# A change to a kernel

A Trainium2 kernel in Tile. Each change is traced through the code before it is run; then its result is given, and at the end why.

## The inputs

From the reference program:

~~~python
D_MODEL = 1024
BATCH = 1
SEQ = 256
DEPTH = 1
HEAD_DIM = 64
N_HEADS_MOBA = 8
N_HEADS_SB = 8
MOBA_WIDTH = N_HEADS_MOBA * HEAD_DIM
SB_WIDTH = N_HEADS_SB * HEAD_DIM
N_BRANCHES = 2
IN_WIDTH = 3 * MOBA_WIDTH + 3 * SB_WIDTH + N_BRANCHES * D_MODEL
MOBA_BLOCK = 256
MOBA_TOPK = 3
MOBA_Q_CHUNK = 16
SB_Q_BLOCK = 128
D_FF = 2816
CONV_WIDTH = 3
REL_BUCKETS = 32
REL_MAX_DIST = 128
NORM_EPS = 1e-6
NEG_INF = -1e30
DEPTH_2 = 2
GRID_W = 64
CTX_LEN = 256
EPS = 1e-6
A_WIDTH = D_MODEL // 2
A_CONV_W = 31
B_GROUPS = 4
B_WIDTH = D_MODEL // 2
B_GROUP_DIM = B_WIDTH // B_GROUPS
C_WIDTH = D_MODEL // 2
C_CONV_W = 3
N_Q_HEADS = (D_MODEL // 2) // HEAD_DIM
N_KV_HEADS = max(N_Q_HEADS // 4, 1)
Q_GROUP = N_Q_HEADS // N_KV_HEADS
ATT_WIDTH = N_Q_HEADS * HEAD_DIM
KV_WIDTH = N_KV_HEADS * HEAD_DIM
WINDOW = 128
BLOCK = 128
ROPE_BASE = 10000.0
NEG_INF_2 = -1e30
EVEN_IN = 3 * A_WIDTH + 2 * B_WIDTH
EVEN_MIX = A_WIDTH + B_WIDTH
ODD_MIX = C_WIDTH + ATT_WIDTH
def setup_inputs(seed=0):
    out = dict(first_inputs(seed))
    for name, value in second_inputs(seed + 1).items():
        if name != "x":
            out[name + "_2"] = value
    return out
def setup_inputs(seed=0):
    import zlib
    import numpy as np
    out = dict(_drawn_inputs(seed))
    spreads = {}
    factors = {'b_conv': 4.628,
     'ctx_2': 16.248,
     'c_ctx_2': 7.575,
     'e_norm_2': 8.0,
     'e_b_mod_2': 5.238,
     'e_a_conv_b_2': 8.0,
     'e_a_ln_g_2': 8.0,
     'e_a_ln_b_2': 8.0,
     'e_a_pw_b_2': 8.0,
     'o_norm_2': 7.673,
     'o_b_mod_2': 3.637,
     'o_sink_2': 8.0,
     'final_norm_2': 8.43}
    for name, (base, spread) in spreads.items():
        noise = np.random.default_rng([zlib.crc32(name.encode()), seed]).standard_normal(out[name].shape)
        drawn = base * np.exp(spread * noise) if base else spread * noise
        out[name] = __import__('jax').numpy.asarray(drawn.astype(out[name].dtype))
    for name, factor in factors.items():
        out[name] = (out[name] * factor).astype(out[name].dtype)
    return out
~~~

## The kernel

This version passes the check below. Parts that the changes do not touch are left out, as marked.

~~~python
import math
from contextlib import ExitStack, nullcontext
import numpy as np
import concourse.bass as bass
import concourse.tile as tile
from concourse import mybir
from concourse._compat import with_exitstack
F = mybir.dt.float32
R = mybir.dt.float32r
AF = mybir.ActivationFunctionType
ALU = mybir.AluOpType
PSUM = bass.MemoryType.PSUM
DRAM = bass.MemoryType.DRAM
T = 256
D = 1024
DFF = 2816
KW = {"schedule_with_timeline_sim": True}
NEG = -1e30
EPS = 1e-6
BIG = 13
FQ, FN = 2, (1, 0, 2, 2)
# ... lines 22 to 27 stand in the diff
EL = 132
CG = 1
F1 = 6
F2 = 8
OQ, ON = 3, (2, 0, 1, 2)
RLD, REL, HK = 0, 2, 3
def _bucket(n):
    n_f = np.maximum(n, 16).astype(np.float32)
    large = 16 + (np.log(n_f / np.float32(16)) / np.float32(math.log(8.0)) * np.float32(16)).astype(np.int32)
    return np.where(n < 16, n, np.minimum(large, 31))
def shape_constants():
    f = np.float32
    p = np.arange(128)
    eye = np.eye(128, dtype=f)
    tri = (p[:, None] >= p[None, :]).astype(f)
    ones = np.ones((128, 128), f)
    swap = np.zeros((128, 128), f)
    swap[p, p ^ 16] = 1.0
    stick = np.where(p[:, None] < p[None, :], 0.0, NEG).astype(f)
    z = np.zeros((128, 128), f)
    sel = np.zeros((128, 12), f)
    for j in range(8):
        sel[j::32, j] = 1.0
# ... lines 51 to 54 left out
    k_0 = np.concatenate([eye, sel, ones], axis=1).astype(f)
    k_a = np.concatenate([tri, stick, z, stick], axis=1).astype(f)
# ... lines 57 to 74 left out
    m1 = np.where(p[None, :] >= p[:, None], 0.0, NEG).astype(f)
    m0 = np.where(p[None, :] <= p[:, None], 0.0, NEG).astype(f)
    k_f = np.concatenate([m1, z, z, z, m0, z, z], axis=1).astype(f)
# ... lines 78 to 90 left out
def whole(ctx: ExitStack, tc: tile.TileContext, I, out):
    nc = tc.nc
    V, S, PE, G, Q = nc.vector, nc.scalar, nc.tensor, nc.gpsimd, nc.sync
    cp = ctx.enter_context(tc.tile_pool(name="cp", bufs=1))
    wp = ctx.enter_context(tc.tile_pool(name="wp", bufs=4))
    bp = ctx.enter_context(tc.tile_pool(name="bp", bufs=BIG))
    xp = ctx.enter_context(tc.tile_pool(name="xp", bufs=4))
    tp = ctx.enter_context(tc.tile_pool(name="tp", bufs=6))
    up = ctx.enter_context(tc.tile_pool(name="up", bufs=2))
    sp = ctx.enter_context(tc.tile_pool(name="sp", bufs=8))
    mm = ctx.enter_context(tc.tile_pool(name="mm", bufs=3, space=PSUM))
    at = ctx.enter_context(tc.tile_pool(name="at", bufs=4, space=PSUM))
# ... lines 103 to 105 left out
    def nm(s):
        uid[0] += 1
        return f"{s}_{uid[0]}"
    def big(shape, dt=F, s="b"):
        return bp.tile(shape, dt, tag="b4", name=nm(s))
    def tmp(shape, dt=F, s="t"):
        return tp.tile(shape, dt, tag="t2", name=nm(s))
    def tmp3(shape, s="t3", dt=F):
        return tp.tile(shape, dt, tag="t3", name=nm(s), bufs=4)
    def tmpw(shape, s):
        return tp.tile(shape, F, tag="ws", name=nm(s), bufs=3)
# ... lines 117 to 119 left out
    def bank(s="ps"):
        if wide[0]:
            wide[1] += 1
            if wide[1] % 2:
                return abank(s)
        return mm.tile([128, 512], F, tag="mm", name=nm(s))
    def abank(s="pa"):
        return at.tile([128, 512], F, tag="at", name=nm(s))
    def two(ap):
        return ap.rearrange("p (a b) -> p a b", a=2)
# ... lines 130 to 145 left out
    def vtrans(key, tl, n):
        ps = abank()
# ... lines 148 to 155 left out
    eye, sel, ones = k0[:, 0:128], k0[:, 128:140], k0[:, 140:268]
# ... lines 157 to 159 left out
    def tokens(src, s):
        t = [big([128, D], s=s) for _ in range(2)]
# ... lines 162 to 167 left out
        raw = wp.tile([128, 2048], F, tag="raw", name=nm("raw"), bufs=5)
# ... lines 169 to 171 left out
    def split(v, k, c, after=None):
        h = wp.tile([128, k, c], R, tag="wh", name=nm("wh"))
        l = wp.tile([128, k, c], R, tag="wl", name=nm("wl"))
        S.copy(h, v)
        with tc.issue_after(after) if after else nullcontext():
            last[0] = V.tensor_tensor(l, v, h.bitcast(F), op=ALU.subtract).ins
        return h, l
    def split_to(src, hv, lv):
        S.copy(hv, src)
        V.tensor_tensor(lv, src, hv.bitcast(F), op=ALU.subtract)
    def parts(k, s, new=big):
        nt = -(-k // 4)
        return Parts([new([128, 4, 256], R, s + "h") for _ in range(nt)],
                     [new([128, 4, 256], R, s + "l") for _ in range(nt)], 4)
    def stream(s):
        return parts(8, s, lambda shape, dt, s: xp.tile(shape, dt, tag="x", name=nm(s)))
# ... lines 188 to 193 left out
    def silu_cols(cols_ap, n, dsts):
        th = small(n, "th")
        S.activation(th, cols_ap, AF.Tanh, scale=0.5)
        V.scalar_tensor_tensor(th, th, 1.0, cols_ap, op0=ALU.add, op1=ALU.mult)
        for i, d in enumerate(dsts):
            V.tensor_scalar(d, th[:, 8 * i : 8 * i + 8], 0.5, None, op0=ALU.mult)
    ps = abank()
# ... lines 201 to 204 left out
    def flush():
        while pending:
            pending.pop(0)()
    def mod_done(dst, cps, kind, bname, g, i0, n):
# ... lines 209 to 211 left out
        if kind == "sc":
            V.scalar_tensor_tensor(dst, cps, 1.0, bc, op0=ALU.add, op1=ALU.add)
            gc = col(g, i0 % 8, n)
            V.tensor_tensor(dst, dst, gc.rearrange("p (n t) -> p n t", t=2) if n > 1 else gc, op=ALU.mult)
        else:
            V.tensor_tensor(dst, cps, bc, op=ALU.add)
# ... lines 218 to 221 left out
    for w, cz, off, b, kind, g, outs in (
# ... lines 223 to 232 left out
        ts = [cp.tile([128, 8], F, tag=nm("mc"), name=nm("mc")) for _ in outs]
        for i in range(4):
            todo.append((w, cz, off, i, b, kind, g, outs, ts))
    n_todo = len(todo)
    loaded, mod_ps = [], [None]
    def mod_load():
        spec = todo.pop(0)
        o0 = spec[2] + 256 * spec[3]
        loaded.append((spec, load(spec[0][:, o0 : o0 + 256], 8, 256)))
    def mod_mul():
        (w, cz, off, i, b, kind, g, outs, ts), raw = loaded.pop(0)
        if i == 0:
            mod_ps[0] = sm.tile([128, 512], F, tag="sm", name=nm("psm"))
        ps = mod_ps[0]
        for k in range(2):
            for q in range(4):
                PE.matmul(ps[32 * q : 32 * q + 32, 0:256], cz[:, 4 * k + q, 6 - 2 * i : 38 - 2 * i], raw[:, 4 * k + q, :],
                          start=i + k == 0, stop=i + k == 4, tile_position=(0, 32 * q), skip_group_check=True)
# ... lines 251 to 253 left out
        S.copy(ms, ps[:, 0:256])
        def finish():
            pc = abank("pmc")
            for t in range(2):
                PE.matmul(pc[:, 8 * t : 8 * t + 8], ms[:, 128 * t : 128 * t + 128], sel[:, 0:8],
                          start=t == 0, stop=True, skip_group_check=True)
            cps = pc[:, 0:16].rearrange("p (t n s) -> p n t s", t=2, s=2)
            for j, o in enumerate(outs):
                mod_done(ts[j], cps[:, :, :, j], kind, b, g, off // 128, 8)
                cols[o] = ts[j]
        pending.append(finish)
    def fill(n, limit=99):
        for _ in range(n):
            flush()
            if loaded:
                mod_mul()
            if todo and n_todo - len(todo) < limit:
                mod_load()
    def quarter():
        flush()
        mod_mul()
    def need(name):
        flush()
        while name not in cols:
            fill(1)
            flush()
    def transposed(xin, xT):
        for k2 in range(4):
            ps = abank()
            for j in range(2):
                for a in range(2):
                    k = 2 * k2 + j
                    PE.transpose(ps[:, 256 * j + 128 * a : 256 * j + 128 * a + 128],
                                 xin[a][:, 128 * k : 128 * k + 128], eye)
            if k2 % 2:
                S.copy(xT[:, 2 * k2 : 2 * k2 + 2, :], two(ps))
            else:
                V.tensor_copy(xT[:, 2 * k2 : 2 * k2 + 2, :], two(ps))
    def rstd_tokens(xin):
        ss = small(2, "ss")
        for a in range(2):
            junk = big([128, D], s="junk")
            S.activation(junk, xin[a], AF.Square, accum_out=ss[:, a : a + 1])
        V.tensor_scalar(ss, ss, 1.0 / D, EPS, op0=ALU.mult, op1=ALU.add)
# ... lines 298 to 300 left out
    class Sums:
        def __init__(self, n, m=1):
            self.ps = abank()
            self.n, self.m = n, m
            self.i = [0] * m
            self.late = []
            self.part = None
        def later(self, sl, w=0):
            self.late.append((sl, w))
        def catch_up(self):
            for sl, w in self.late:
                self.add(sl, w)
            self.late = []
        def add(self, sl, w=0):
            i = self.i[w]
            g = i % 4
            PE.matmul(self.ps[32 * g : 32 * g + 32, 256 * w : 256 * w + 256], ones[:, 0:32], sl,
                      start=w == 0 and i < 4, stop=i >= self.n - 4, tile_position=(0, 32 * g),
                      skip_group_check=True)
            self.i[w] += 1
        def collect(self):
            self.catch_up()
            w = 256 * self.m
            self.part = part = tmp([128, 512], s="part")
            S.copy(part[:, :w], self.ps[:, :w])
        def result(self, s):
            if not self.part:
                self.collect()
            part = self.part
            ps = abank()
            for t in range(2 * self.m):
                PE.matmul(ps[:, t : t + 1], part[:, 128 * t : 128 * t + 128], sel[:, s : s + 1],
                          start=t == 0, stop=True, skip_group_check=True)
            return ps[:, 0 : 2 * self.m]
    def plain_squares(c, xT, sums):
        sq = tmp([128, 256], s="sq")
        S.activation(sq, xT[:, c], AF.Square)
        sums.later(sq)
    def rstd_of(mean_sq, n=2):
        ve = small(n, "ve")
        V.tensor_scalar(ve, mean_sq, EPS, None, op0=ALU.add)
        r = small(n, "rstd")
        G.tensor_tensor(r, ve, nhalf[:, 0:n], op=ALU.pow)
        return r
    def spread(r):
        ps = abank()
        dg = tmp([128, 2, 128], s="dg")
        V.tensor_tensor(dg, eye[:, None, :].to_broadcast([128, 2, 128]), r[:, :, None].to_broadcast([128, 2, 128]),
                        op=ALU.mult)
        PE.matmul(ps[:, 0:256], ones, dg.rearrange("p a b -> p (a b)"), start=True, stop=True)
        return ps[:, 0:256]
    def modulated(xT, rb, A, B, X, ks=range(8)):
        us = {}
        def low(k):
            newest[0] = V.scalar_tensor_tensor(X.l(k), us[k], B[:, k : k + 1], X.h(k).bitcast(F), op0=ALU.add,
                                               op1=ALU.subtract).ins
        for k in ks:
            u = us[k] = tmp([128, 256], s="um")
            V.scalar_tensor_tensor(u, xT[:, k], A[:, k : k + 1], rb, op0=ALU.mult, op1=ALU.mult)
            S.activation(X.h(k), u, AF.Identity, bias=B[:, k : k + 1])
# ... lines 361 to 363 left out
    def mac_b(dst, h, l, c, X, k, kk, first, last):
        wh, wl = h[:, kk, c : c + 128], l[:, kk, c : c + 128]
        PE.matmul(dst, wh, X.h(k), start=first, stop=False, skip_group_check=True)
        PE.matmul(dst, wh, X.l(k), start=False, stop=False, skip_group_check=True)
        PE.matmul(dst, wl, X.h(k), start=False, stop=last, skip_group_check=True)
    def run(gen, n=9999):
        for _ in range(n):
            if next(gen, 1) == 1:
                return
    def gen_b(src, nk, Xs, evac, hook=None, prime=False, first=0):
        ncol = src.shape[1]
        wid = min(512 if nk == 4 else 256, ncol)
        kc = min(nk, 8)
        ns = len(Xs)
        for c in range(0, ncol, wid):
            raws = [(k0_, min(kc, nk - k0_)) for k0_ in range(0, nk, kc)]
            pss = None
            for k0_, kn in raws:
                rv = load(src[128 * k0_ : 128 * (k0_ + kn), c : c + wid], kn, wid)
                per = min(1024 // kc, wid)
                if pss is None:
                    pss = [bank() for _ in range(wid // 128 * ns // 2)]
                if prime and c == 0:
                    hls = [split(rv[:, :, s0 : s0 + per], kn, per) for s0 in range(0, wid, per)]
                    yield
                    for kk in range(kn):
                        for ct, (h, l) in enumerate(hls):
                            mac_b(pss[0][:, 256 * ct : 256 * ct + 256], h, l, 0, Xs[0], kk, kk,
                                  kk == 0 and ct == 0, kk == nk - 1)
                        if kk < kn - 1:
                            yield
                    evac(1, pss[0])
                    yield
                    continue
                for s0 in range(0, wid, per):
                    h, l = split(rv[:, :, s0 : s0 + per], kn, per)
                    for j in range(per // 128):
                        ct = s0 // 128 + j
                        for n in range(kn):
                            kk = (n + first) % kn
                            k = k0_ + kk
                            for i, X in enumerate(Xs):
                                u = ct * ns + i
                                dst = pss[u // 2][:, 256 * (u % 2) : 256 * (u % 2) + 256]
                                mac_b(dst, h, l, 128 * j, X, k, kk, k0_ + n == 0 and u % 2 == 0, k0_ + n == nk - 1)
                            if n < kn - 1:
                                yield
                        if k0_ + kn == nk and (ns == 2 or ct % 2 == 1):
                            evac(c // 128 + ct, pss[(ct * ns + ns - 1) // 2])
                        yield
                if hook:
                    hook()
    def proj_b(*a, **kw):
        run(gen_b(*a, **kw))
    def gen_a(src, Xs, evac, hook=None):
        pss = [bank() for _ in range(2)] + [abank() for _ in range(2 * len(Xs) - 2)]
        for c in range(2):
            raw = load(src[512 * c : 512 * c + 512, :], 4, 512)
            for s in range(2):
                h, l = split(raw[:, 2 * s : 2 * s + 2, :], 2, 512)
                for kk in range(2):
                    mac_a(pss, Xs, h[:, kk], l[:, kk], 4 * c + 2 * s + kk)
                    yield
            if hook:
                hook()
        for i, p in enumerate(pss):
            evac(i, p)
    def proj_a(*a, **kw):
        run(gen_a(*a, **kw))
    def weave(gen, *acts):
        for n, *fs in acts:
            run(gen, n)
            for f in fs:
                f()
        run(gen)
    def mac_a(pss, Xs, wh, wl, k):
        for i, p in enumerate(pss):
            X, t0 = Xs[i // 2], 128 * (i % 2)
            xh, xl = X.h(k)[:, t0 : t0 + 128], X.l(k)[:, t0 : t0 + 128]
# ... lines 443 to 446 left out
    X = stream("xm")
    A_m = cp.tile([128, 8], F, tag="A_m", name="A_m")
    B_m = cp.tile([128, 8], F, tag="B_m", name="B_m")
    win = I["w_in"][0]
    v0, v1 = tmp([128, 128], s="v0"), tmp([128, 128], s="v1")
    def ada_load(k):
        res = []
        for i in range(2):
# ... lines 455 to 457 left out
            res.append(t)
        return res
    def ada_products(raws, early=False):
        ps = sm.tile([128, 512], F, tag="sm", name=nm("psm"))
        for k in range(4):
            for q in range(4):
                kk = 4 * (q % 2) + k
                PE.matmul(ps[32 * q : 32 * q + 32, 0:128], cz1[:, kk, 6:38], raws[q // 2][:, kk, :],
                          start=k == 0, stop=k == 3, tile_position=(0, 32 * q))
        ms = tmp([128, 128], s="msb")
        (V.tensor_copy if early else S.copy)(ms, ps[:, 0:128])
        return ms
    def ada_use(k, ms):
        ps = abank()
# ... lines 472 to 474 left out
        modulated(xT, rb, A_m, B_m, X, [k])
    def win_load(k):
        return load(win[128 * k : 128 * k + 128, 0:1536], 1, 1536)
    def win_qk(k):
        h, l = hl[k][0]
        dst = [acc_q[ct // 2][:, 256 * (ct % 2) : 256 * (ct % 2) + 256] for ct in range(8)]
        for ct in range(8):
            w = h[:, 0, 128 * ct : 128 * ct + 128]
            PE.matmul(dst[ct], w, X.h(k), start=k == 0 and ct % 2 == 0, stop=False, skip_group_check=True)
            PE.matmul(dst[ct], w, X.l(k), start=False, stop=False, skip_group_check=True)
        for ct in (0, 1, 4, 5, 2, 3, 6, 7):
            PE.matmul(dst[ct], l[:, 0, 128 * ct : 128 * ct + 128], X.h(k), start=False, stop=k == 7,
                      skip_group_check=True)
            if k == 7 and ct % 2 == 1:
                o, i = (qa if ct < 4 else ka_)[:, ct % 4 - 1 : ct % 4 + 1, :], two(acc_q[ct // 2])
                if ct < 4:
                    V.tensor_scalar(reverse(o), blocks(i), 0.125, None, op0=ALU.mult)
                else:
                    (V.tensor_copy if ct == 5 else S.copy)(o, i)
    def win_v(k):
        h, l = hl[k][1]
        mac_a(acc_v, [X], h[:, 0], l[:, 0], k)
# ... lines 497 to 503 left out
    def split_win(k, after=None):
# ... lines 505 to 516 left out
    rbp = spread(rx)
# ... lines 518 to 522 left out
    acc_q = [bank() for _ in range(3)] + [abank()]
    acc_v = [abank() for _ in range(2)]
    with tc.manual_schedule(engines={PE.engine, Q.engine}):
        for i in range(8):
            if i == 7:
                va = big([128, 2, 512], s="va")
                qa = big([128, 4, 256], s="qa")
                ka_ = big([128, 4, 256], s="ka")
# ... lines 531 to 541 left out
            if i == RLD:
                ka = tmpw([128, 512], "kap")
                Q.dma_start(ka, I["k_a"])
                tri, stick = ka[:, 0:128], ka[:, 128:512]
                kb = big([32, 768], s="kb")
                Q.dma_start(kb, I["k_b"])
                rl = tmp([8, 32], s="rl")
                Q.dma_start(rl, I["rel_bias"])
            if i == REL:
                ps = abank()
# ... lines 552 to 554 left out
                ps = abank()
                PE.matmul(ps[:8, :384], rlT, kb[:, 0:384], start=True, stop=True)
                bz = tmp([8, 384], s="bz")
                V.tensor_tensor(bz, ps[:8, :384], kb[:8, 384:768], op=ALU.add)
                dr = dp.tile([8, 384], F, tag="dr", name="dr")
                Q.dma_start(dr, bz)
            if i == HK:
                hk = [big([128, 4, 256], s="hk") for _ in range(2)]
# ... lines 563 to 566 left out
                vtrans(5, v1, n1)
                silu_cols(vT[5][:, 0:16], 16, [cz2[:, :, 6], cz2[:, :, 7]])
    for i in range(2):
        S.copy(va[:, i], acc_v[i])
    cT = cp.tile([128, 8, 256], F, tag="cT", name="cT")
    c_in = tokens(I["ctx_2"], "cin")
    rbc = cp.tile([128, 256], F, tag="rbc", name="rbc")
    def qk_proj(c0, scale, s):
        o = big([128, 4, 256], s=s)
        def ev(ct, ps):
            V.tensor_scalar(o[:, ct - 1 : ct + 1, :], two(ps), scale, None, op0=ALU.mult)
        return o, gen_b(win[:, c0 : c0 + 512], 8, [X], ev)
    def pv_pair(hp, v, pT, X_o, rev=False):
        ps = abank()
        for j in range(2):
            hc = 128 * hp + 64 * j
            PE.matmul(ps[64 * j : 64 * j + 64, 0:256], v[:, 0, hc : hc + 64], pT[:, j, 0:256],
                      start=True, stop=False, tile_position=(0, 64 * j), skip_group_check=True)
        for j in range(2):
            hc = 128 * hp + 64 * j
            PE.matmul(ps[64 * j : 64 * j + 64, 128:256], v[:, 1, hc : hc + 64], pT[:, j, 256:384],
                      start=False, stop=True, tile_position=(0, 64 * j), skip_group_check=True)
# ... lines 589 to 594 stand in the diff
            for j in range(2):
                p = slice(64 * j, 64 * j + 64)
                PE.matmul(qp[j][:, o : o + n], qa[p, hp, t : t + 128], ka_[p, hp, 0:n], start=first, stop=True,
                          tile_position=(64 * j, 0), skip_group_check=True)
        s = tmp3([128, 768], "s")
        m = small(4, "m")
        views = []
        for j in range(2):
            h = 2 * hp + j
            gh = hk[h // 4][:, h % 4, :]
            views.append((s[:, 384 * j : 384 * j + 128], qp[j][:, 0:128], gh[:, 128:256]))
            views.append((s[:, 384 * j + 128 : 384 * j + 384], qp[j][:, 128:384], gh))
        for i, (o, a, b) in enumerate(views):
            V.tensor_tensor_reduce(out=o, in0=a, in1=b, op0=ALU.add, op1=ALU.max, accum_out=m[:, i : i + 1],
                                   scale=1.0, scalar=-3e38)
        V.tensor_scalar(m, m, -1.0, None, op0=ALU.mult)
        den = small(4, "den")
        for i, (o, a, b) in enumerate(views):
            S.activation(o, o, AF.Exp, bias=m[:, i : i + 1], accum_out=den[:, i : i + 1])
        V.reciprocal(den, den)
        for i, (o, a, b) in enumerate(views):
            V.tensor_scalar(o, o, den[:, i : i + 1], None, op0=ALU.mult)
        return s
    def moba_2(hp, s):
        pT = tmp3([128, 2, 384], "pT")
        for j in range(2):
            ps = abank()
# ... lines 622 to 624 left out
            S.copy(pT[:, j], ps[:, 0:384])
        return pT
    def moba_3(hp, pT):
        pv_pair(hp, va, pT, XA, True)
    def steps(n, *stages):
        vals = [None] * n
        for i in range(n + len(stages) - 1):
            for d, f in enumerate(stages):
# ... lines 633 to 635 left out
    def load_quarters(n):
        def f():
            assert not loaded
            for _ in range(n):
                mod_load()
        return f
    def paced(gen, n):
        with tc.issue_after(last[0]):
            run(gen, n)
    def stages(*fs):
        vals = {}
        def at(d, i):
            def f():
                vals[i] = fs[d](i, vals[i]) if d else fs[d](i)
            return f
        return [lambda i, d=d: at(d, i) for d in range(len(fs))]
    vr = big([128, 4, 128], s="vr")
    vn = [vrows(vr[:, i], specs, i + 1) for i, specs in enumerate((
        [("b_conv", r128(I["b_conv"][0])), ("o_b", r128(I["o_b_mod_2"][0])),
         ("a_b", r128(I["e_a_conv_b_2"][0])), ("ln_g", r128(I["e_a_ln_g_2"][0])),
         ("ln_b", r128(I["e_a_ln_b_2"][0])), ("pw_b", r128(I["e_a_pw_b_2"][0])),
         ("c_w", I["o_c_conv_w_2"][0].rearrange("t (n p) -> (t n) p", p=128)),
         ("fin", r128(I["final_norm_2"]))],
        [("w_c0", r128(I["w_conv"][0, 0])), ("w_c1", r128(I["w_conv"][0, 1]))],
        [("w_c2", r128(I["w_conv"][0, 2]))],
        [("a_w", I["e_a_conv_w_2"][0].rearrange("t (n p) -> (t n) p", p=128))]))]
    def turn_vectors():
        for i in range(4):
# ... lines 664 to 728 stand in the diff
        need("sc_ec")
        XC = parts(8, "xc")
        modulated(cT, rbc, cols["sc_ec"], cols["sh_ec"], XC)
        valc = big([128, 4, 256], s="valc")
        def ev_valc(ct, ps):
            V.tensor_copy(valc[:, ct - 1 : ct + 1, :], two(ps))
        proj_b(ewin[:, 0:512], 8, [XC], ev_valc, hook=f3)
        run(conv_glu(XC, Uc, valc, 0, hook=f3))
        return XC, valc
    def conv_glu(X, U, val, i, hook=None, prime=False):
        c0 = 2 * i
        G.memset(U[:, c0 : c0 + 2, 0:15], 0.0)
        G.memset(U[:, c0 : c0 + 2, 271:286], 0.0)
        def ev(ct, ps):
            ct += c0
            t = tmp([128, 2, 256], s="ag")
            S.activation(t, two(ps), AF.Tanh, scale=0.5)
            V.scalar_tensor_tensor(U[:, ct - 1 : ct + 1, 15:271], t, 1.0, val[:, ct - 1 : ct + 1, :],
                                   op0=ALU.add, op1=ALU.mult)
        return gen_b(ewin[:, 512 + 256 * i : 768 + 256 * i], 8, [X], ev, hook=hook, prime=prime)
    def conv_taps(U, cv, cs=range(4)):
        for c in cs:
            acc = cv[:, c]
            V.tensor_scalar(acc, U[:, c, 0:256], col("a_w", c), col("a_b", c), op0=ALU.mult, op1=ALU.add)
            yield
            for t in range(1, 31):
                V.scalar_tensor_tensor(acc, U[:, c, t : t + 256], col("a_w", 4 * t + c), acc,
# ... lines 756 to 766 stand in the diff
            V.tensor_tensor(cc, cc, mean[:, None, :].to_broadcast([128, 2, 256]), op=ALU.subtract)
            sq = tmpw([128, 2, 256], "sq")
            S.activation(sq, cc, AF.Square)
            for j in range(2):
                sums.add(sq[:, j])
        rb = spread(rstd_of(sums.result(11)))
        for c in range(4):
            u = cv[:, c]
            V.tensor_tensor(u, u, rb, op=ALU.mult)
            S.activation(u, u, AF.Silu, scale=col("ln_g", c), bias=col("ln_b", c))
            split_to(u, LU.h(c), LU.l(c))
    wide[0] = True
    XM = parts(8, "mix")
    f3 = lambda: fill(1, 20 - FQ)
    ctaps = iter(())
    def mixed(cg):
        c0 = 256 * cg
        def tanh_to(t):
            return lambda ct, ps: S.activation(t, two(ps), AF.Tanh, scale=0.5)
        def ev_a(ct, ps):
            V.scalar_tensor_tensor(m, ta, 1.0, two(ps), op0=ALU.add, op1=ALU.mult)
        def ev_b(ct, ps):
            V.scalar_tensor_tensor(tb, tb, 1.0, two(ps), op0=ALU.add, op1=ALU.mult)
            V.tensor_tensor(tb, tb, m, op=ALU.add)
            split_to(tb, XM.hs(2 * cg, 2), XM.ls(2 * cg, 2))
        if cg < 2:
            ta = ga[:, 2 * cg : 2 * cg + 2, :]
        else:
            ta = tmp([128, 2, 256], s="ta")
            proj_b(win[:, 3072 + c0 : 3328 + c0], 8, [X], tanh_to(ta), hook=lambda: (paced(ctaps, 6), f3()))
# ... lines 797 to 799 left out
        proj_b(win[:, 4096 + c0 : 4352 + c0], 8, [X], tanh_to(tb), hook=lambda: (paced(ctaps, 6), f3()))
        proj_b(I["w_br_sb"][0][:, c0 : c0 + 256], 4, [XB], ev_b, hook=lambda: paced(ctaps, 6))
    for cg in range(4):
        mixed(cg)
        if cg == CG:
            XC, valc = ctx_in()
            cvc = big([128, 4, 256], s="cvc")
            ctaps = conv_taps(Uc, cvc, (0, 1))
    need("gt_m")
    def residual(xT, gate, sums, squares):
        def ev(ct, ps):
            sums.catch_up()
            for j in range(2):
                c = ct - 1 + j
                V.scalar_tensor_tensor(xT[:, c], ps[:, 256 * j : 256 * j + 256], gate[:, c : c + 1], xT[:, c],
                                       op0=ALU.mult, op1=ALU.add)
                squares(c, xT, sums)
        return ev
    sums = Sums(8)
    g = gen_b(I["w_out"][0], 8, [XM], residual(xT, cols["gt_m"], sums, plain_squares))
    weave(g, (FL[0], f3), (FL[1], f3), (FL[2], f3, flush), (FL[3], load_quarters(FQ)))
    glu = conv_glu(XC, Uc, valc, 1, prime=True)
    run(glu, 1)
    X = stream("xf")
    XH = parts(22, "hf")
    wup = I["w_up"][0]
    def conv3(c0, ps, dst):
        for j in range(2):
            c = c0 + j
            p = ps[:, 256 * j : 256 * j + 256]
            S.activation(dst[:, j], p, AF.Identity, scale=col("w_c2", c), bias=col("b_conv", c))
            V.scalar_tensor_tensor(dst[:, j, 1:], p[:, :-1], col("w_c1", c), dst[:, j, 1:],
                                   op0=ALU.mult, op1=ALU.add)
            V.scalar_tensor_tensor(dst[:, j, 2:], p[:, :-2], col("w_c0", c), dst[:, j, 2:],
                                   op0=ALU.mult, op1=ALU.add)
    def up_val(i, prime=False):
        val = tmp([128, 2, 256], s="val")
        return val, gen_b(wup[:, 256 * i : 256 * i + 256], 8, [X], lambda ct, ps: conv3(2 * i, ps, val), prime=prime)
    def up_gate(i, val, prime=False):
        def ev(ct, ps):
            gt = tmp([128, 2, 256], s="gate")
            conv3(22 + 2 * i, ps, gt)
            S.activation(gt, gt, AF.Gelu_apprx_tanh)
            V.tensor_tensor(gt, gt, val, op=ALU.mult)
            split_to(gt, XH.hs(2 * i, 2), XH.ls(2 * i, 2))
        return gen_b(wup[:, DFF + 256 * i : DFF + 256 * i + 256], 8, [X], ev, prime=prime,
                     hook=lambda: (paced(ctaps, 1), fill(1, 26)))
    val, g = up_val(0, True)
    engines = pe | {V.engine, S.engine}
    with tc.manual_schedule(engines=engines):
# ... lines 850 to 852 left out
        sums.collect()
        quarter()
        run(glu, FN[1])
        r = rstd_of(sums.result(10))
# ... lines 857 to 859 left out
        flush()
        rb = spread(r)
        run(glu, FN[3])
        modulated(xT, rb, cols["sc_f"], cols["sh_f"], X)
        gate = up_gate(0, val, True)
        run(gate, 1)
        for _ in range(8):
# ... lines 867 to 880 left out
    sums = Sums(8, 2)
    def both_squares(c, xT, sums):
        sq = tmp([128, 2, 256], s="sq")
        S.activation(sq[:, 0], xT[:, c], AF.Square)
        S.activation(sq[:, 1], xT[:, c], AF.Square, scale=col("g_final", c))
        for w in range(2):
            sums.later(sq[:, w], w)
    g = gen_b(I["w_down"][0], 22, [XH], residual(xT, cols["gt_f"], sums, both_squares), hook=lambda: paced(ctaps, 5))
    run(g, EL)
    for _ in range(EN):
# ... lines 891 to 894 left out
    valx = big([128, 4, 256], s="valx")
    ag_ = cp.tile([128, 8], F, tag="Ag", name="Ag")
    V.tensor_tensor(ag_, cols["sc_e"], col("g_final", 0, 8), op=ALU.mult)
    X = stream("xe")
    abh = tmp3([128, 2, 512], "abh", R)
    abl = tmp3([128, 2, 512], "abl", R)
    def fourier_weights(i):
        ps = abank()
        PE.matmul(ps, kd[:, 128 * i : 128 * i + 128], fw.rearrange("p g e -> p (g e)"), start=True, stop=True)
        split_to(ps, abh[:, i], abl[:, i])
    gx = gen_b(ewin[:, 0:512], 8, [X], lambda ct, ps: S.copy(valx[:, ct - 1 : ct + 1, :], two(ps)),
               hook=lambda: fill(1, 30), prime=True)
    ve = small(4, "ve")
    r12 = small(4, "r12")
    with tc.manual_schedule(engines=engines):
        run(gx, 1)
        flush()
        mod_mul()
        fourier_weights(0)
        sums.collect()
        flush()
        mod_mul()
        res = sums.result(10)
        V.tensor_scalar(ve[:, 0:2], res[:, 0:2], EPS, None, op0=ALU.add)
        V.scalar_tensor_tensor(ve[:, 2:4], ve[:, 0:2], EPS, res[:, 2:4], op0=ALU.mult, op1=ALU.add)
        G.tensor_tensor(r12, ve, nhalf, op=ALU.pow)
        fourier_weights(1)
        flush()
        if EN > 2:
            mod_mul()
        rb2 = spread(r12[:, 2:4])
        modulated(xT, rb2, ag_, cols["sh_e"], X, range(4))
        flush()
        modulated(xT, rb2, ag_, cols["sh_e"], X, range(4, 8))
    LC = parts(4, "lc")
    fh = tmp3([128, 2, 512], "fh", R)
    fo = tmp3([128, 2, 512], "fo", R)
    for k in range(2):
        kct = tmp([128, 512], s="kc")
        Q.dma_start(kct, I["k_c"][:, 512 * k : 512 * k + 512])
        split_to(kct, fh[:, k], fo[:, k])
    wide[0] = False
    run(gx)
    for i in range(2):
        if i == XP:
            XC = parts(8, "xc")
            modulated(cT, rbc, cols["sc_ec"], cols["sh_ec"], XC)
        run(conv_glu(X, Ux, valx, i, lambda: fill(1, 32)))
    cvx = big([128, 4, 256], s="cvx")
    xtaps = conv_taps(Ux, cvx)
    def silu_gate(c0):
        sg = [big([128, 2, 512], s="sg") for _ in range(2)]
        def ev(ct, ps):
            o = sg[ct // 2][:, ct % 2]
            S.activation(o, ps, AF.Silu)
        proj_b(ewin[:, c0 : c0 + 512], 8, [X, XC], ev, hook=lambda: (paced(xtaps, 14), fill(1, 36)))
# ... lines 951 to 955 left out
    bvh = [big([128, 2, 512], R, s="bvh") for _ in range(2)]
    bvl = [big([128, 2, 512], R, s="bvl") for _ in range(2)]
    proj_a(ewin[:, 1536:2048], [XC, X], lambda i, ps: split_to(ps, bvh[1 - i // 2][:, i % 2], bvl[1 - i // 2][:, i % 2]),
           hook=lambda: (paced(xtaps, 14), fill(1, 36)))
    if LNP == 1:
        layer_norm(cvc, LC)
    YC, Y = (Parts([None, big([128, 4, 256], R, s + "h")], [None, big([128, 4, 256], R, s + "l")], 4)
# ... lines 963 to 965 left out
    def fourier_1(i):
        s, g = units[i]
        ps = bank()
# ... lines 969 to 973 left out
        ph = tmp([128, 512], R, "ph")
        pl = tmp([128, 512], R, "pl")
        split_to(ps, ph, pl)
# ... lines 977 to 979 left out
    def fourier_2(i, v):
        s, g = units[i]
        ph, pl = v
        if g % 2 == 0:
            yps[0] = abank()
        d = yps[0][:, 256 * (g % 2) : 256 * (g % 2) + 256]
        for j in range(2):
            ah, al = abh[:, j, 128 * g : 128 * g + 128], abl[:, j, 128 * g : 128 * g + 128]
            xh, xl = ph[:, 256 * j : 256 * j + 256], pl[:, 256 * j : 256 * j + 256]
            PE.matmul(d, ah, xh, start=g % 2 == 0 and j == 0, stop=False, skip_group_check=True)
            PE.matmul(d, ah, xl, start=False, stop=False, skip_group_check=True)
            PE.matmul(d, al, xh, start=False, stop=j == 1, skip_group_check=True)
        if g % 2:
            P = (Y, YC)[s]
            t = tmp([128, 2, 256], s="yb")
            V.tensor_tensor(t, two(yps[0]), sgb[g // 2][:, :, 256 * s : 256 * s + 256], op=ALU.mult)
            split_to(t, P.hs(3 + g, 2), P.ls(3 + g, 2))
    fourier = steps(8, fourier_1, fourier_2)
    def own(P, s):
        P.hi[0], P.lo[0] = big([128, 4, 256], R, s + "h"), big([128, 4, 256], R, s + "l")
    def pointwise(L, P, s):
        def ev(ct, ps):
            t = tmp([128, 2, 256], s="ya")
            for j in range(2):
                c = ct - 1 + j
                V.scalar_tensor_tensor(t[:, j], ps[:, 256 * j : 256 * j + 256], col("pw_b", c),
                                       sga[c // 2][:, c % 2, 256 * s : 256 * s + 256], op0=ALU.add, op1=ALU.mult)
            split_to(t, P.hs(ct - 1, 2), P.ls(ct - 1, 2))
        proj_b(I["e_a_pw_w_2"][0], 4, [L], ev)
    run(fourier, 5)
    fill(1, 36)
# ... lines 1011 to 1014 left out
    LX = parts(4, "lx")
    layer_norm(cvx, LX)
    rb1 = spread(r12[:, 0:2])
# ... lines 1018 to 1020 left out
    sums_c = Sums(8)
    f4 = lambda: fill(1, 40 - OQ)
    weave(gen_b(I["e_w_out_2"][0], 8, [YC], residual(cT, cols["gt_ec"], sums_c, plain_squares)),
          (16, f4), (16, f4), (16, f4))
    own(Y, "y")
    XK = parts(8, "xk")
    sums_x = Sums(8)
    with tc.manual_schedule(engines=pe):
        pointwise(LX, Y, 0)
        g = gen_b(I["e_w_out_2"][0], 8, [Y], residual(xT, cols["gt_e"], sums_x, plain_squares), first=4)
        run(g, 2)
        sums_c.collect()
        run(g, 4)
        r = rstd_of(sums_c.result(10))
        run(g, 7)
        rb = spread(r)
        xk_part = lambda k: lambda: modulated(cT, rb, cols["sc_oc"], cols["sh_oc"], XK, range(k, k + 2))
        weave(g, (3, f4, xk_part(0)), (8, xk_part(2)), (8, f4, xk_part(4)), (8, xk_part(6)), (5, f4, flush),
              (3, load_quarters(OQ)))
    win = I["o_w_in_2"][0]
    rope = big([128, 640], s="rope")
    Q.dma_start(rope, I["k_e"])
    msk = big([128, 896], s="msk")
# ... lines 1044 to 1048 left out
    def roped(raw, dst, n):
        ps = abank()
# ... lines 1051 to 1057 left out
        V.tensor_tensor(dst, dst, t, op=ALU.add)
    def gen_perm(c0, evac):
        ps = None
        raws = [load(win[512 * half : 512 * half + 512, c0 : c0 + 512], 4, 512) for half in range(2)]
        for t in range(4):
            h = wp.tile([128, 8, 128], R, tag="wh", name=nm("wh"))
            l = wp.tile([128, 8, 128], R, tag="wl", name=nm("wl"))
            for half in range(2):
# ... lines 1066 to 1068 left out
                split_to(v, hv, lv)
# ... lines 1070 to 1078 left out
    def stacked(src, first, second):
        S.copy(first[0:64], src[0:64])
        V.tensor_tensor(first[64:128], src[0:64], first[0:64].bitcast(F), op=ALU.subtract)
        S.copy(second[64:128], src[64:128])
        V.tensor_tensor(second[0:64], src[64:128], second[64:128].bitcast(F), op=ALU.subtract)
    def doubled(src, first, second, low):
        S.copy(first[0:64], src[0:64])
        S.copy(second[64:128], src[64:128])
        S.copy(first[64:128], src[0:64])
        S.copy(second[0:64], src[64:128])
        V.tensor_tensor(low[0:64], src[0:64], first[0:64].bitcast(F), op=ALU.subtract)
        V.tensor_tensor(low[64:128], src[64:128], second[64:128].bitcast(F), op=ALU.subtract)
    def keys_values(Xk, s):
        c = slice(256 * s, 256 * s + 256)
        def ev(ct, ps):
            if s:
                doubled(ps[:, 0:256], kA[:, c], kB[:, c], kl[:, c])
            else:
                kr.append(tmp([128, 256], s="kr"))
                S.copy(kr[0], ps[:, 0:256])
            S.copy(vt[:, c], ps[:, 256:512])
# ... lines 1100 to 1105 left out
        ps = abank()
# ... lines 1107 to 1119 left out
    with tc.manual_schedule(engines=engines):
# ... lines 1121 to 1133 left out
        for _ in range(8):
# ... lines 1135 to 1141 left out
        S.activation(qr[t], ps, AF.Copy, scale=0.125)
# ... lines 1143 to 1147 left out
    def win_1(u):
        t, j, qt = u // 4, u // 2 % 2, u % 2
        h = t + 4 * j
        ps = abank()
        q = (qA, qB)[j][:, t, 128 * qt : 128 * qt + 128]
        PE.matmul(ps, q, (kA, kB)[j], start=True, stop=False)
# ... lines 1154 to 1157 left out
        V.tensor_tensor_reduce(out=s, in0=ps, in1=mk, op0=ALU.add, op1=ALU.max, accum_out=m,
                               scale=1.0, scalar=-3e38)
        V.tensor_scalar(m, m, sink[:, h : h + 1], -1.0, op0=ALU.max, op1=ALU.mult)
        den, es = small(1, "wd"), small(1, "we")
        S.activation(s, s, AF.Exp, bias=m, accum_out=den)
        S.activation(es, sink[:, h : h + 1], AF.Exp, bias=m)
        V.tensor_tensor(den, den, es, op=ALU.add)
        V.reciprocal(den, den)
        V.tensor_scalar(s, s, den, None, op0=ALU.mult)
# ... lines 1167 to 1177 left out
        ps = abank()
# ... lines 1179 to 1197 left out
        V.tensor_tensor(o, o, two(ps), op=ALU.mult)
# ... lines 1199 to 1210 left out
    with tc.manual_schedule(engines=pe):
# ... lines 1212 to 1235 left out
    sums = Sums(8)
# ... lines 1237 to 1250 left out
        raw = wp.tile([128, 8, 256], F, tag="raw", name=nm("raw"), bufs=5)
# ... lines 1252 to 1255 left out
        ps = bank()
# ... lines 1257 to 1302 left out
~~~

## The check

Each version is built for the chip and then run in the instruction-level simulator with its race detector on. The run must end, and the outputs must be finite and agree with the reference within bounds. A version can fail by a data race, a semaphore race, a deadlock, NaN or inf, wrong values, a read of memory that it has not written, or a refusal by the build. The simulator fills memory that was never written with NaN and refuses most reads of bytes that still belong to an earlier tile. Tile gives a tile its slot at its first write; tiles of one tag take their slots in the order in which the code first writes them, while other ready work may be reordered; a deadlock over slots is found when the kernel is built.

## Change 1, to the kernel above

~~~diff
--- before.py
+++ after.py
@@ -22,6 +22,10 @@
 EN = 3
 QN = 10, 4, 7, 4, 4, 3
 WN = 4, 4
+AT = (0, 0, 10, 14, 14, 21, 25, 25, 34, 38, 47, 51,
+      32, 32, 34, 36, 38, 46, 49, 58,
+      56, 62, 78, 84, 97, 86, 101, 98, 106, 112, 120, 126)
+FT = (0, 4, 13, 19, 28, 34, 42, 60, 74, 94, 116)
 FL = 16, 16, 10, 6
 LNP = 0
 XP = 0
@@ -589,6 +593,7 @@
         src, h, l = ps[:, None, 0:256], X_o.hs(hp, 1), X_o.ls(hp, 1)
         split_to(*((reverse(src), blocks(h), blocks(l)) if rev else (src, h, l)))
     XA = parts(4, "oa")
+    qb = kb_ = None
     def moba_1(hp):
         qp = [abank(), abank()]
         for o, t, n, first in ((0, 0, 128, True), (128, 128, 256, False)):
@@ -664,65 +669,102 @@
             vtrans(i + 1, vr[:, i], vn[i])
         V.tensor_scalar(vT[4], vT[4], 0.5, None, op0=ALU.mult)
     m1, m2, m3 = stages(moba_1, moba_2, moba_3)
-    f1 = lambda: fill(1, F1)
-    pe = {PE.engine}
-    with tc.manual_schedule(engines=pe):
-        m1(0)()
-        m1(1)()
-        f1()
-        qb, g = qk_proj(1536, 0.125, "qb")
-        weave(g, (4, f1), (6, m2(0)), (3, f1), (1, m3(0), m1(2)), (5, f1), (2, m2(1)), (4, m3(1), m1(3)), (3, f1))
-        transposed(c_in, cT)
-        sums = Sums(8)
-        norm = []
-        def squares(k):
-            sums.catch_up()
-            for j in range(4):
-                plain_squares(k + j, cT, sums)
-        kb_, g = qk_proj(2048, 1.0, "kb")
-        squares(0)
-        weave(g, (2, f1, m2(2)), (2, lambda: squares(4)), (2, m3(2)), (1, sums.catch_up), (3, f1), (1, sums.catch_up), (3, lambda: norm.append(rstd_of(sums.result(10)))), (1, f1, m2(3)),
-              (2, lambda: S.copy(rbc, spread(norm[0]))), (2, m3(3)), (3, f1), (4, flush, turn_vectors))
-    vb = big([128, 2, 512], s="vb")
-    XB = parts(4, "ob")
+    tr = big([128, 256], R, s="tr")
+    S.copy(tr[:, 0:128], tri)
+    S.copy(tr[:, 128:256], ones)
     def stick_1(hp):
         zs = tmp3([128, 2, 384], "zs")
+        qp = [abank(), abank()]
+        for o, t, n, q0, first in ((0, 0, 256, 0, True), (256, 128, 128, 128, False)):
+            for j in range(2):
+                p = slice(64 * j, 64 * j + 64)
+                PE.matmul(qp[j][:, o : o + n], kb_[p, hp, t : t + 128], qb[p, hp, q0 : q0 + n], start=first, stop=True,
+                          tile_position=(64 * j, 0), skip_group_check=True)
         for j in range(2):
-            ps = abank()
-            qh = qb[64 * j : 64 * j + 64, hp, :]
-            kh = kb_[64 * j : 64 * j + 64, hp, :]
-            PE.matmul(ps[:, 0:256], kh[:, 0:128], qh, start=True, stop=True, skip_group_check=True)
-            PE.matmul(ps[:, 256:384], kh[:, 128:256], qh[:, 128:256], start=False, stop=True, skip_group_check=True)
-            V.tensor_tensor(zs[:, j], ps[:, 0:384], stick, op=ALU.add)
+            V.tensor_tensor(zs[:, j], qp[j][:, 0:384], stick, op=ALU.add)
         l = tmp3([128, 2, 384], "lg")
         S.activation(l, zs, AF.Abs)
         S.activation(l, l, AF.Exp, scale=-1.0)
         S.activation(l, l, AF.Ln, bias=1.0)
         V.scalar_tensor_tensor(l, zs, 0.0, l, op0=ALU.max, op1=ALU.add)
-        return zs, l
-    def stick_2(hp, zl):
-        zs, l = zl
-        for j in range(2):
-            ps = abank()
-            PE.matmul(ps[:, 0:256], tri, l[:, j, 0:256], start=True, stop=False, skip_group_check=True)
-            PE.matmul(ps[:, 128:256], ones, l[:, j, 256:384], start=False, stop=True, skip_group_check=True)
-            PE.matmul(ps[:, 256:384], tri, l[:, j, 256:384], start=False, stop=True, skip_group_check=True)
-            V.tensor_tensor(zs[:, j], zs[:, j], ps[:, 0:384], op=ALU.subtract)
+        lh = big([128, 2, 384], R, "lh")
+        ll = big([128, 2, 384], R, "ll")
+        split_to(l, lh, ll)
+        return zs, lh, ll
+    def stick_2(hp, v):
+        zs, lh, ll = v
+        pa, pb = abank(), abank()
+        for i, x in enumerate((lh, ll)):
+            PE.matmul(two(pa), tr[:, 0:128], x[:, :, 0:256], start=i == 0, stop=False, skip_group_check=True)
+        for i, x in enumerate((lh, ll)):
+            PE.matmul(two(pa)[:, :, 128:256], tr[:, 128:256], x[:, :, 256:384], start=False, stop=i == 1,
+                      skip_group_check=True)
+        for i, x in enumerate((lh, ll)):
+            PE.matmul(two(pb[:, 0:256]), tr[:, 0:128], x[:, :, 256:384], start=i == 0, stop=i == 1,
+                      skip_group_check=True)
+        V.tensor_tensor(zs[:, :, 0:256], zs[:, :, 0:256], two(pa), op=ALU.subtract)
+        V.tensor_tensor(zs[:, :, 256:384], zs[:, :, 256:384], two(pb[:, 0:256]), op=ALU.subtract)
         S.activation(zs, zs, AF.Exp)
         return zs
     def stick_3(hp, zs):
         pv_pair(hp, vb, zs, XB)
-    ga = big([128, 4, 256], s="ga")
-    g0 = gen_b(win[:, 3072:3584], 8, [X], lambda ct, ps: S.activation(ga[:, ct - 1 : ct + 1, :], two(ps), AF.Tanh, scale=0.5))
+    XB = vb = ga = None
+    norm = {}
+    def proj_qb():
+        nonlocal qb
+        qb, g = qk_proj(1536, 0.125, "qb")
+        return g
+    def proj_kb():
+        nonlocal kb_
+        kb_, g = qk_proj(2048, 1.0, "kb")
+        return g
+    def proj_vb():
+        nonlocal vb, XB
+        vb = big([128, 2, 512], s="vb")
+        XB = parts(4, "ob")
+        return gen_a(win[:, 2560:3072], [X], lambda i, ps: S.copy(vb[:, i], ps))
+    def proj_ga():
+        nonlocal ga
+        ga = big([128, 4, 256], s="ga")
+        def ev(ct, ps):
+            S.activation(ga[:, ct - 1 : ct + 1, :], two(ps), AF.Tanh, scale=0.5)
+        return gen_b(win[:, 3072:3584], 8, [X], ev)
+    sums = Sums(8)
+    def squares(k):
+        def f():
+            sums.catch_up()
+            for j in range(2):
+                plain_squares(k + j, cT, sums)
+        return f
+    def ctx_rstd():
+        norm["r"] = rstd_of(sums.result(10))
+    def ctx_spread():
+        S.copy(rbc, spread(norm["r"]))
+    def ctx_turn():
+        transposed(c_in, cT)
     tc.keep_in_program_order(S.preload_act_table_set("natural_log_exp_and_others"))
+    pe = {PE.engine}
+    m1, m2, m3 = stages(moba_1, moba_2, moba_3)
     s1, s2, s3 = stages(stick_1, stick_2, stick_3)
-    f2 = lambda: fill(1, F2)
+    f1 = lambda: fill(1)
+    acts = [m1(0), m1(1), m2(0), m3(0), m1(2), m2(1), m3(1), m1(3), m2(2), m3(2), m2(3), m3(3),
+            ctx_turn, squares(0), squares(2), squares(4), squares(6), ctx_rstd, ctx_spread, turn_vectors,
+            s1(0), s1(1), s2(0), s2(1), s3(0), s1(2), s3(1), s1(3), s2(2), s2(3), s3(2), s3(3)]
+    acts += [f1] * len(FT)
     with tc.manual_schedule(engines=pe):
-        s1(0)()
-        weave(gen_a(win[:, 2560:3072], [X], lambda i, ps: S.copy(vb[:, i], ps)),
-              (2, s1(1)), (2, f2), (1, s2(0)), (2, s2(1)))
-        weave(g0,
-              (5, s3(0), s1(2)), (4, s3(1), s1(3)), (2, f2), (4, s2(2)), (4, s2(3)), (4, s3(2)), (4, f2), (3, s3(3)))
+        step = 0
+        todo_acts = sorted(zip(AT + FT, range(len(acts))))
+        for make, w in ((proj_qb, 1), (proj_kb, 1), (proj_vb, 4), (proj_ga, 1)):
+            g = make()
+            more = True
+            while more:
+                while todo_acts and todo_acts[0][0] <= step:
+                    acts[todo_acts.pop(0)[1]]()
+                more = next(g, 1) != 1
+                step += w if more else 0
+        for _, k in todo_acts:
+            acts[k]()
+        flush()
     ewin = I["e_w_in_2"][0]
     Uc = up.tile([128, 4, 286], F, tag="u", name="Uc")
     def ctx_in():
@@ -756,11 +798,14 @@
                                        op0=ALU.mult, op1=ALU.add)
                 yield
     def layer_norm(cv, LU):
+        sums = Sums(4)
+        for c in range(4):
+            sums.add(cv[:, c])
+        sums.collect()
         ps = abank()
-        for c in range(4):
-            PE.matmul(ps[:, 0:256], ones, cv[:, c], start=c == 0, stop=c == 3)
+        PE.matmul(ps[:, 0:256], ones, sums.part[:, 0:256], start=True, stop=True)
         mean = tmpw([128, 256], "mean")
-        S.activation(mean, ps[:, 0:256], AF.Copy, scale=1.0 / 512)
+        S.activation(mean, ps[:, 0:256], AF.Copy, scale=1.0 / (32 * 512))
         sums = Sums(4)
         for h in range(2):
             cc = cv[:, 2 * h : 2 * h + 2, :]
~~~

### Trace

1. The diff, hunk by hunk.
   - Constants `AT` and `FT`: activity times.
   - `qb = kb_ = None`: bindings for later `nonlocal`.
   - Main hunk: the weaves around MoBA, stick and context become one timed loop. It adds `tr` (tag b4, float32r) and `lh`/`ll` (tag b4). `stick_1` is row-tiled over two "at" banks. `stick_2` handles both heads per matmul. `fill` loses its limits, and the table preload moves earlier.
   - `layer_norm`: the mean comes from a four-quadrant `Sums(4)`, a "t2" tile `part`, and one matmul.

2. Lengths. `AT` holds 12 + 8 + 12 = 32 times; `acts` holds 12 + 8 + 12 = 32 entries before `[f1] * len(FT)`. With 11 fills both sides are 43, so every time meets its intended act.

3. Step counts.
   - For `qk_proj`, `gen_b` has 512 columns, `wid` 256, `per` 128. Each `c` makes two splits of 8 yields, so 32 in all. `proj_qb` covers steps 0–32 and `proj_kb` 32–64.
   - `gen_a` yields 2·2·2 = 8 times at weight 4, covering 64–96. `proj_ga` covers 96–128.
   - The last act, at 126, runs inside the loop.

4. Is anything read before its producer is emitted?
   - `kb_[:, 0:2]` is evacuated before the yield that makes step 48; `s1(0)` runs at 56 and `s1(1)` at 62, using hp 0 and 1. Slices 2 and 3 are complete at 64; `s1(2)` is at 86 and `s1(3)` at 98. `qb` is complete by 32.
   - `vb` is written by `evac(i, p)` after `gen_a`'s last yield. At step 96 the act list is checked first, but `s3(0)` is at 97. The final `next` emits both copies, `proj_ga` starts, and only then does 97 come.
   - `nonlocal` names are bound in `whole`, and `stick_3` looks up `vb` and `XB` at call time. Closed.

5. Stage order: m1(0) 0, m2(0) 10, m3(0) 14; m1(3) 25, m2(3) 47, m3(3) 51; s1(2) 86, s2(2) 106, s3(2) 120; s1(3) 98, s2(3) 112, s3(3) 126. Each `vals[i]` exists when its next stage asks.

6. Context sums.
   - At 32, `ctx_turn` (index 12) precedes `squares(0)` (index 13). `squares(2)` at 34 first adds squares 0 and 1; `squares(6)` at 38 adds 4 and 5; `ctx_rstd` at 46 goes through `collect`, whose `catch_up` adds 6 and 7. That is eight adds, with `stop` at i ≥ 4.
   - At most four `sq` tiles overlap within six "t2" slots.
   - `sums` is rebound only after this loop, so the late-bound closures see the right object.

7. Can the "at" banks deadlock, with PE in program order? The `Sums` tile is first written at 34 and is released by the `collect` copy at 46. Between these come `m3(2)` and possibly `finish`, one bank at a time. The two-bank users are `m1`, over at 25, and `s1`/`s2`, from 56. Three free banks suffice, and no bank waits on a later matmul.

8. Tag b4 has 13 slots and the new tiles use it.
   - Printed live tiles at step 16: `va`, `qa`, `ka_`, one `hk`, two `c_in`, `vr`, `tr`, two of `XA`, `qb`: 11.
   - `m1(3)` at 25 releases `qa`, `ka_` and the second `hk`; `ctx_turn` releases `c_in`; `m3(3)` releases `va`; `turn_vectors` releases `vr`.
   - After `s1(1)`: `tr`, `XA` ×2, `qb`, `kb_`, and two `lh`/`ll` pairs: 9. `s2(0)` and `s2(1)` release both pairs before `s1(2)`.
   - At 98: `tr`, `XA` ×2, `qb`, `kb_`, `lh`/`ll` of hp 2, `vb`, `XB` ×2, `lh`/`ll` of hp 3: 12. `qb` and `kb_` then end, and `ga` comes at 112.
   - The peak is 12. After `s2(3)` `tr` is dead, so the code after the loop meets the former set. Slot bytes do not grow: 3 KiB against 4 KiB.

9. Tag t3 has 4 slots. At 86: `zs0`, `zs1`, `zs2`, `l2` = 4, and `split_to(l, lh, ll)` ends `l2`. `s3(0)` at 97 releases `zs0` before `s1(3)` at 98: `zs1`, `zs2`, `zs3`, `l3` = 4. Had 97 and 98 been swapped, five would be live. The order closes it.

10. `stick_1` matmuls. Row tiles (0,0) and (64,0) read partitions 0–63 and 64–127 and write `qp[0]` and `qp[1]`, separate banks. The Trainium skill's PSUM page faults different row tiles writing one bank together, and that is avoided. The second pass has `start=False` on columns 256–383, whose bits the first matmul's `first_mm` cleared over the whole bank, so it overwrites. The key and query slices equal the removed ones.

11. `stick_2` matmuls.
    - `two(pa)` is [128, 2, 256], 512 fp32, one bank; `x[:, :, 0:256]` has the same shape.
    - `lh` starts the bank and `ll` accumulates; `ones` times `x[:, :, 256:384]` accumulates into columns 128–255 of each half; `pb` gets `tri` times the second key block.
    - The sums match the old three matmuls for both j. `tr` holds only 0 and 1, exact in float32r, and hi plus lo keeps the precision of `l`. Each subtraction has one PSUM input and matching shapes.
    - `tr` is written by `S.copy` from `tri` and `ones` before any stick act.

12. Fills. Could `assert not loaded` fire in `load_quarters`? Without earlier loads, eleven fills give 11 loads and 10 multiplies. `f3` then loads up to 18 and needs one more call to drain: 8 calls. The printed hooks give four from `tb`, two from `ta`, three in `ctx_in` and three in the weave: 12, and `need` only adds. The list is empty there, as before.
    - The first modulation group finishes at fill 6, before `turn_vectors`, as in the old order; the second finishes at 94, after it. Whether left-out lines load quarters earlier is not shown.

13. Banks for projections: `gen_b` holds one "mm" bank per `c`, `gen_a` two of three. `wide[0] = True` comes later. No shortage. The early table preload can only cost extra table loads.

14. `layer_norm`. Each `add` writes `cv[:, c]` column sums to its own quadrant with `start`, so four groups in one bank stay independent; the Trainium skill states that zero regions are per bank × quadrant. Each quadrant repeats its sum on 32 partitions, so `ones` times `part` is 32 times the total, undone by `1.0 / (32 * 512)`. Only `part[:, 0:256]` is written, and only that is read. `sums` is local and rebound afterwards.

15. Weighing. No fault was found. The riskiest access is `s3(0)` reading `vb`, closed by 97 lying after `gen_a`'s final evacuation at 96; next is slot pressure on t3, exactly four, and b4, twelve of thirteen. Some risk remains in left-out lines that may hold further b4 tiles or load quarters. The forecast is that the version ends and agrees with the reference.

Verdict before the run: it passes the check (chance of passing: 80 in 100).

### Result

The version passed the check.

## Why change 1 passed

A near version deadlocked:

~~~text
DeadlockException: Deadlock detected!
Tile pc_1217_8466 (needed by I-8467, InstMemset from kernel.py::1233) is waiting for a slot of tag 'u' of pool 'up' (bufs=2); all of that tag's slots are held by Uc_1780, Ux_5557.
Tile wh_342_1789 (needed by I-1791, InstTensorCopy from kernel.py::179) is waiting for a slot of tag 'wh' of pool 'wp' (bufs=4); all of that tag's slots are held by wh_316_1602, wh_320_1644, wh_328_1698, wh_332_1743.
Tile raw_352_1889 (needed by I-1890, InstDMACopy from kernel.py::174) is waiting for a slot of tag 'raw' of pool 'wp' (bufs=5); all of that tag's slots are held by raw_312_1594, raw_330_1722, raw_340_1786, raw_345_1819, raw_351_1887.
[cut]
~~~

From that version to this one:

~~~diff
--- before.py
+++ after.py
@@ -25,5 +25,5 @@
 AT = (0, 0, 10, 14, 14, 21, 25, 25, 34, 38, 47, 51,
       32, 32, 34, 36, 38, 46, 49, 58,
-      56, 62, 78, 84, 97, 86, 101, 92, 106, 112, 120, 126)
+      56, 62, 78, 84, 97, 86, 101, 98, 106, 112, 120, 126)
 FT = (0, 4, 13, 19, 28, 34, 42, 60, 74, 94, 116)
 FL = 16, 16, 10, 6
~~~

The easiest place to break was the eighth time of the third `AT` row, the one for `s1(3)`: 98 here, 92 in the near version. `s3(0)` has time 97, and `vb` is first written at 96, when `gen_a` runs `S.copy(vb[:, i], ps)`.

At 92, tag "t3" (`bufs=4`) still holds `zs` of hp 0, 1 and 2. Once the `l` of hp 2 is released, the `zs` of hp 3 takes the fourth slot, so its `l` must wait until `s3(0)` has read the `zs` of hp 0. `split_to(l, lh, ll)` waits with it. `lh`, `ll` and `vb` share tag "b4", whose tiles are first written in code order, so `vb` waits behind `lh`. But `s3(0)` reads `vb`. That closes a cycle over two tags.

At 98, `vb` comes before `lh` and `s3(0)` before the `l` of hp 3, so t3 needs exactly four.

The message's printed lines name "u", "wh" and "raw", not t3 or b4. Four held `wh` tiles likely reflect a stalled PE, kept in program order by `tc.manual_schedule(engines=pe)`. The rule is Tile's slot order given with the check. The differing line is that one time.

On a chip. No chip run of this version is shown, and a pass in the simulator leaves that open.

The trace in hindsight. The forecast was right. Step 9 decided it: four t3 tiles, with `s3(0)` at 97 ahead of `s1(3)` at 98; step 4 supplied the other half, `vb` written at 96.



Recounted: 43 acts, 128 steps, 12 of 13 b4 slots, four t3 tiles, 12 `f3` calls. Step 9 stopped at the slot count; it did not follow the b4 order from `lh` to `vb`, which makes the wait circular at 92. Its swapped order was not run.

Steps 8 and 12 rested partly on left-out lines, as did the b4 total. The pass settles the doubts about slots, `assert not loaded` and the values in the simulator only.

To carry over. When a timed list moves a stage that allocates tiles from several tags, count the live tiles of each tag at its new time, and check whether a tile waiting for a slot holds back, through first-write order in another tag, the operand that the releasing stage reads.
